# A change to a kernel

A Trainium2 kernel in raw Bass. Each change is traced through the code before it is run; then its result is given, and at the end why.

## The inputs

From the reference program:

~~~python
D_MODEL = 1024
BATCH = 1
SEQ = 256
DEPTH = 2
MEM_LEN = 256
HEAD_DIM = 64
ROPE_THETA = 10000.0
NORM_EPS = 1e-6
BLOCK = 128
SWA_HEADS = 8
SWA_KV_HEADS = 2
SWA_WINDOW = 128
MLA_HEADS = 8
MLA_Q_RANK = 384
MLA_KV_RANK = 256
MLA_NOPE_DIM = 64
MLA_ROPE_DIM = 32
MLA_V_DIM = 64
A_Q = SWA_HEADS * HEAD_DIM
A_KV = SWA_KV_HEADS * HEAD_DIM
EVEN_IN = A_Q + 2 * A_KV + MLA_Q_RANK + MLA_KV_RANK + MLA_ROPE_DIM
EVEN_SPLITS = [A_Q, A_Q + A_KV, A_Q + 2 * A_KV, A_Q + 2 * A_KV + MLA_Q_RANK,
               A_Q + 2 * A_KV + MLA_Q_RANK + MLA_KV_RANK]
EVEN_OUT = SWA_HEADS * HEAD_DIM + MLA_HEADS * MLA_V_DIM
DIL_HEADS = D_MODEL // HEAD_DIM
DIL_PATTERNS = ((128, 1), (512, 4), (2048, 16))
X_HEADS = 4
X_HEAD_DIM = 128
FFN_HIDDEN = -(-8 * D_MODEL // (3 * 256)) * 256
GRID_W = 64
CTX_LEN = 256
EPS = 1e-6
POOL_WINDOWS = (2, 4, 8, 16)
POOL_GROUPS = 4
POOL_GROUP_DIM = D_MODEL // 16
POOL_WIDTH = POOL_GROUPS * POOL_GROUP_DIM
SGU_CHUNK = 128
SGU_HEADS = 4
NA_KH = 8
def setup_inputs(seed=0):
    out = dict(first_inputs(seed))
    for name, value in second_inputs(seed + 1).items():
        if name != "x":
            out[name + "_2"] = value
    return out
def setup_inputs(seed=0):
    import zlib
    import numpy as np
    out = dict(_drawn_inputs(seed))
    spreads = {}
    factors = {'l0_mix_norm': 8.0,
     'l0_sinks': 7.463,
     'l0_q_norm': 8.0,
     'l0_kv_norm': 8.0,
     'l0_x_norm': 8.0,
     'l0_mem_norm': 8.0,
     'l0_ffn_norm': 6.231,
     'l1_mix_norm': 8.0,
     'l1_x_norm': 8.0,
     'l1_mem_norm': 8.0,
     'l1_ffn_norm': 6.571,
     'ctx_2': 21.48,
     'pool_scale_2': 2.708,
     'na_rpb_2': 7.528,
     'c_ctx_2': 8.0}
    for name, (base, spread) in spreads.items():
        noise = np.random.default_rng([zlib.crc32(name.encode()), seed]).standard_normal(out[name].shape)
        drawn = base * np.exp(spread * noise) if base else spread * noise
        out[name] = jnp.asarray(drawn.astype(out[name].dtype))
    for name, factor in factors.items():
        out[name] = (out[name] * factor).astype(out[name].dtype)
    return out
~~~

## The kernel

This version passes the check below. Parts that the changes do not touch are left out, as marked.

~~~python
from contextlib import ExitStack
import numpy as np
import concourse.bass as bass
from concourse import mybir
F32 = mybir.dt.float32
F32R = mybir.dt.float32r
I32 = mybir.dt.int32
ACT = mybir.ActivationFunctionType
ALU = mybir.AluOpType
AX = mybir.AxisListType
P = 128
D = 1024
KD = D // P
S = 256
# ... lines 15 to 17 left out
SWA_H, MLA_H, DIL_H, X_H, NA_H = 8, 8, 16, 4, 8
FFN1 = 2816
FFN2 = 4096
BANK = 512
# ... lines 22 to 24 left out
CONST_COLS = {}
# ... lines 26 to 33 left out
VEC_A = [("l0_mix_norm", 8), ("l0_x_norm", 8), ("l0_mem_norm", 8), ("l0_ffn_norm", 8),
# ... lines 35 to 41 left out
        at = base
# ... lines 43 to 47 left out
def constants():
    c = np.zeros((P, NCONST), np.float32)
    def put(name, a):
        lo, hi = CONST_COLS[name]
# ... lines 52 to 88 left out
    spread = np.zeros((P, 4, P))
# ... lines 90 to 93 left out
def masks():
# ... lines 95 to 103 left out
    return np.ascontiguousarray(m.reshape(P, 3 * BANK)).astype(np.float32)
def pool_matrices():
    t = np.arange(S)
    a = np.zeros((4, S, S))
    for g, w in enumerate((2, 4, 8, 16)):
        lo, hi = np.clip(t - w // 2, 0, S), np.clip(t + w - w // 2, 0, S)
        inside = (t[:, None] >= lo[None, :]) & (t[:, None] < hi[None, :])
        a[g] = inside / (hi - lo)[None, :] - np.eye(S)
    a = a.reshape(4, NB, P, S).transpose(2, 1, 0, 3)
    return np.ascontiguousarray(a.reshape(P, NB * 4 * S)).astype(np.float32)
def build(nc, A, out):
    vcol = vec_columns()
    ctx = ExitStack()
    with ctx:
        def sb(name, shape, dt=F32):
            return ctx.enter_context(nc.sbuf_tensor(name, shape, dt))
        def sem(name):
            return ctx.enter_context(nc.semaphore(name))
        XC = sb("resid", [P, KD, 2 * S])
# ... lines 123 to 128 left out
        BIAS = sb("bias", [P, NB, NA_H, S])
        MASK = sb("mask", [P, 3 * BANK])
        CST = sb("cst", [P, NCONST])
        ROPE = sb("rope", [P, 4, S])
        SM = sb("scores", [P, 4, BANK])
        RSTD = sb("rstd", [P, 2 * S])
        PT = sb("probs_t", [P, 2, 2, BANK])
        VEC = sb("vec", [P, 256])
        MODC = sb("mod", [P, 96, 2])
        MGAIN = sb("mgain", [P, 2, KD, 2])
        SILC = sb("silc", [P, KD, 32])
        SINK = sb("sink", [P, 2, SWA_H])
        STAT = sb("stat", [P, 6, 8])
# ... lines 142 to 150 stand in the diff
        RROW2 = bass.AP(tensor=RROW.tensor, offset=RROW.offset, ap=[list(RROW.ap[0]), [0, 2], [1, S]])
        SKEW = nc.dram_tensor("skew", [2, 120, 64, 127], F32, kind="Internal").ap()
        def const(name, rows=P):
            lo, hi = CONST_COLS[name]
            return CST[0:rows, lo:hi]
        ident, ones = const("ident"), const("ones")
        row_of_two = [bass.AP(tensor=ident.tensor, offset=ident.offset + e, ap=[[ident.ap[0][0], 2], [0, 64]])
                      for e in range(2)]
        def view(t, base, shape, p0=0, p1=P):
# ... lines 160 to 167 left out
            return bass.AP(tensor=t[:].tensor, offset=p0 * n + base, ap=[[n, p1 - p0]] + dims)
        TMP = view(PT, 2 * BANK, (2, BANK))
        def wk(base, *shape, **kw):
            return view(WK, base, shape, **kw)
        class Pair:
            def __init__(self, high, low):
                self.high, self.low = high, low
            def tokens(self, lo, hi):
                return Pair(self.high[:, :, lo:hi], self.low[:, :, lo:hi])
            def tiles(self, lo, hi):
                return Pair(self.high[:, lo:hi, :], self.low[:, lo:hi, :])
# ... lines 179 to 244 left out
        def part(src, base, n, at=0):
# ... lines 246 to 361 left out
        pieces, raw_at, landed, after, arrivals = {}, {}, {}, {}, []
# ... lines 363 to 383 left out
        def two_blocks(q, k, mask, v, dst, dv, h, sink=None, past=False):
            lo = 64 * (h % 2) if dv == 64 else 0
# ... lines 386 to 453 left out
        root_done = sem("root_done")
        gain_done = sem("gain_done")
        spread_done = sem("spread_done")
        val_done = sem("val_done")
# ... lines 458 to 536 left out
        def _(pe):
            st = {"phase": 0, "acc": 0, "unit": 0, "split": 0, "task": 0, "sq": 0, "freed": 0, "store": 0,
                  "pair": 0, "rope": 0, "spread": 0, "steps": 0}
            mm = nc.tensor.matmul
# ... lines 541 to 619 left out
            def turned(w, cols, src, kt, T, M=P, ready=None):
# ... lines 621 to 669 left out
            def columns():
# ... lines 671 to 675 left out
                for c in range(4):
                    ins = nc.tensor.transpose(cols_bank[p][:, P * c:P * c + P], RSTD[:, P * c:P * c + P], ident)
                ins.then_inc(cols_full, 1)
            def late_rows(q):
# ... lines 680 to 682 left out
                for s in range(vectors(q)):
                    for j in range(4):
                        ins = mm(PSO[32 * j:32 * j + 32, S * s:S * s + S], ones[:, 0:32],
                                 mod_sum(q, s)[:, S * j:S * j + S], start=True, stop=True)
                ins.then_inc(mod_summed, 1)
            def late_columns(q):
# ... lines 689 to 691 left out
                for c in range(2 * vectors(q)):
                    ins = nc.tensor.transpose(PSS[1][:, P * c:P * c + P], RSTD[:, P * c:P * c + P], ident)
# ... lines 694 to 702 left out
            def mean_square(sq, nt, T, busy=0):
                b, w = bank(), T // 4
                for k in range(nt):
                    if k == nt - 2:
                        keep_busy(busy, PSO)
                    st["sq"] += 1
                    pe.wait_ge(sq_done, st["sq"])
                    for j in range(4):
# ... lines 711 to 716 stand in the diff
                st["spread"] += 1
                pe.wait_ge(root_done, st["spread"])
                for j in range(4):
                    ins = mm(dst[:, to + w * j:to + w * j + w], sel[:, P * j:P * j + P], RSTD[:, at:at + w],
                             start=True, stop=True)
                if column:
                    for j in range(4):
                        lo = w * (j % 2)
                        ins = mm(dst[lo:lo + w, T + j // 2:T + j // 2 + 1], RSTD[:, at:at + w], sel[:, P * j:P * j + 1],
                                 start=True, stop=True)
                ins.then_inc(spread_done, 1)
            def keep_busy(n, spare):
                for _ in range(n):
                    nc.tensor.transpose(spare[:, 0:P], ident, ident)
            def copied(g):
                pe.wait_ge(acc_free[g % 4], g // 4 + 1)
            def rotate(raw, rot, name, g):
                copied(g)
                for r in raw:
# ... lines 736 to 739 left out
                    for j in range(r.shape[1]):
                        ins = mm(b[p0:p0 + n, S * j:S * j + S], rot[p0:p0 + n, p0:p0 + n], r[:, j, :],
                                 start=True, stop=True)
                    ins.then_inc(acc_full, 1)
            def attention(tasks, mods=0, lead=None, tail=None, keys=None, ropes=None, late=None, busy={}):
# ... lines 745 to 748 left out
                def scores(j):
# ... lines 750 to 752 left out
                    for n in range(2):
                        for e in range(2):
                            q, k, at = tasks[2 * j + e]["scores"][n]
                            ins = mm(PSS[e][:, at:at + k.shape[1]], q, k, start=True, stop=True)
# ... lines 757 to 768 left out
                def output(j):
# ... lines 770 to 774 left out
                    for n in range(kb):
                        for e in range(2):
                            t = tasks[2 * j + e]
                            lo, dv, c = t["at"]
                            v, at, w, to = t["sums"][n]
# ... lines 780 to 785 left out
                pe.wait_ge(rope_done, turned_by if ropes is None else ropes)
# ... lines 787 to 848 left out
            def turn_out(u, g):
# ... lines 850 to 854 left out
                for k in (2 * u, 2 * u + 1):
                    if u == 3:
                        copied(g + k - (KD - 1))
                    for t in range(NB):
                        ins = nc.tensor.transpose(OUT_T[t][k // 4][:, P * (k % 4):P * (k % 4) + P],
                                                  XC[:, k, P * t:P * t + P], ident)
                ins.then_inc(turned_out, 1)
            def last_product(src, step):
                x, far = src.tokens(0, S), src.tokens(S, 2 * S)
                four = [P * j for j in range(4)]
                wa, a = grid(take(4, 512), 4, 512), st["split"] - 1
                turned(wa, four, x, 4, S)
                step()
                wb, b = grid(take(4, 512), 4, 512), st["split"] - 1
                turned(wb, four, x, 4, S)
                step()
                turned(wa, four[0:2], far, 4, S)
                mean_square(sq_half[0], KD, S)
                acc = bank()
                for j in range(2):
                    c = slice(P * (2 + j), P * (3 + j))
# ... lines 876 to 878 left out
                    if j == 0:
                        spread(S)
                ins.then_inc(acc_full, 1)
                split_free[a] = (acc_full, st["acc"])
                turned(wb, four[0:2], far, 4, S)
                late_rows(5)
                turned(wb, four[2:4], far, 4, S)
# ... lines 886 to 897 left out
                    ins.then_inc(acc_full, 1)
            def by_head_tile(n):
# ... lines 900 to 906 stand in the diff
            b = bank()
# ... lines 908 to 916 stand in the diff
                if l == 0:
                    project(1, at_pair, ready=ready)
                    pe.wait_ge(mem_in, 16)
                    turn_in(nat[1])
# ... lines 921 to 927 stand in the diff
                    b = bank()
                    for t in range(NB):
                        c = slice(P * t, P * t + P)
# ... lines 931 to 940 left out
                    for m in range(2):
                        c = slice(P * m, P * m + P)
# ... lines 943 to 945 left out
                        if m == 0:
                            spread(S)
# ... lines 948 to 950 left out
                    rotate(swa_raw, const("rot64"), "swa", st["acc"] - 3)
# ... lines 952 to 954 left out
                    turned(w, [96 * h for h in range(4)], cqn, 3, S, M=96)
                    mean_square(sq_ckv, 2, S)
                    turned(w, [96 * h for h in range(4, 6)], cqn, 3, S, M=96)
                    used()
                    spread(S, at=S)
                    turned(grid(take(3, 192), 3, 192), [0, 96], cqn, 3, S, M=96)
                    used()
                    heads = lambda x, k: x[:, k, :].rearrange("p (h d) -> p h d", h=8)[:, :, 64:128]
                    def mla_lead():
                        wh, wl = w = grid(take(2, 1024), 2, 1024)
                        need(st["store"])
                        turned(w, [P * h for h in range(8)], ckvn, 2, S)
                        rotate(mla_raw, const("rot_mla"), "mla", st["acc"] - 5)
                        for t in range(NB):
                            c = slice(P * t, P * t + P)
# ... lines 970 to 977 left out
                else:
                    out = []
                    for i in range(10):
# ... lines 981 to 983 left out
                        else:
                            values(1)
# ... lines 986 to 992 stand in the diff
                    attention(dil_tasks, MODS, lead=lambda: values(1), tail=heads_product, busy={(1, "scores"): 5, (1, "second"): 6})
                pe.wait_ge(cols_free, st["pair"])
                side_by_side(3, ot)
# ... lines 996 to 1002 stand in the diff
                project(2, ot, m=4, kt=4, ready=by_head_tile(4))
                ready = one_by_one()
# ... lines 1005 to 1009 left out
                for kind, c in ffn_turns:
                    tiles = FFN_CHUNKS[c][1]
                    if kind == "in" and c == 0:
# ... lines 1013 to 1019 stand in the diff
                    if kind == "in":
                        st["store"] += tiles // 2
                        done[c] = st["store"]
                    else:
                        need(done[c])
# ... lines 1025 to 1031 stand in the diff
                            side_by_side(4, hidden(c, S), kt=tiles)
            for l in range(2):
                T = 2 * S if l == 0 else S
                blocks = list(range(T // P))
                if l == 0:
# ... lines 1037 to 1041 left out
                    b = bank()
                    for j, t in enumerate((2, 3)):
                        ins = product(b[:, 256 * j:256 * j + 256],
# ... lines 1045 to 1051 stand in the diff
                    straight(wb, 256, at_pair, KD, [0, 1])
                    split_free[bb] = (acc_full, st["acc"])
                    mean_square(sq_last, KD, S)
# ... lines 1055 to 1064 left out
                if l == 0:
                    spread(S, at=P, dst=PSO, to=0)
# ... lines 1067 to 1071 left out
                for s in range(T // S):
                    b = bank()
                    for i in range(2):
                        for t in range(NB):
                            for e in range(2):
                                g = 2 * i + e
                                ins = mm(b[64 * e:64 * e + 64, S * i:S * i + S], pn[:, NB * s + t, 64 * g:64 * g + 64],
                                         pool_a[:, t, g, :], start=t == 0, stop=t == 1)
                    ins.then_inc(acc_full, 1)
                if l:
                    spread(S, at=S)
                for s in range(T // S):
# ... lines 1084 to 1086 left out
                    for i in range(2):
                        ins = mm(b[:, S * i:S * i + S], wpool[:, i, :], po[:, i, S * s:S * s + S], start=True, stop=True)
                    ins.then_inc(acc_full, 1)
                pe.wait_ge(ln_done, 4 if l == 0 else 6)
                for s in range(T // S):
# ... lines 1092 to 1094 left out
                    for i in range(2):
                        for c in range(NB):
                            for e in range(2):
                                h, at = 2 * i + e, S * i + P * c
                                ins = mm(b[64 * e:64 * e + 64, at:at + P], vs[:, NB * s + c, 64 * h:64 * h + 64],
# ... lines 1100 to 1102 left out
                for i in range(5):
# ... lines 1104 to 1109 left out
                    if i:
                        rotate(na_raw(T)[i - 1:i], const("rot_axial"), f"na{l}",
                               st["acc"] - 1 - (len(banks(2, T)) if i < 2 else 2))
                gates = []
                def gate_tail(stores):
                    gates.append(take(8, P))
                    turned(grid(gates[0], 8, P), [0], at_pair, KD, T)
# ... lines 1117 to 1122 left out
                for src, kt in ((pot(T), 2), (sot(T), 2), (ot_na(T), 4)):
                    for m in range(KD):
# ... lines 1125 to 1129 left out
                        else:
                            w = take(8, P)
                            turned(grid(w, 8, P), [0], at_pair, KD, T)
                        turned(grid(w, kt, P, base=8 * P), [0], src, kt, T)
# ... lines 1134 to 1136 left out
                if l:
                    side_by_side(4, merged(T), ready=lambda k: base + k + 1)
# ... lines 1139 to 1147 stand in the diff
                if l == 0:
                    tables_free.append(st["split"] + 8)
# ... lines 1150 to 1156 left out
                for kind, c in ffn2_turns(T):
                    if kind == "in":
# ... lines 1159 to 1165 left out
                        st["store"] += tiles * T // BANK
# ... lines 1167 to 1186 left out
        def _(pool):
# ... lines 1188 to 1204 left out
            def rope(raw, cosv, name):
                for g, r in zip(rotated[name], raw):
                    pool.wait_ge(acc_full, g + 1)
                    nc.gpsimd.tensor_tensor(r, r, cosv(r), ALU.mult).then_inc(rot_done, 1)
                    st["rot"] += 1
                    pool.wait_ge(rot_done, st["rot"])
            def attention(tasks, lead=None):
                slots, first = prob_slots(tasks), st["task"]
                for n, t in enumerate(tasks):
# ... lines 1214 to 1217 left out
                    nc.gpsimd.tensor_scalar(p, p, STAT[:, n % len(slots), 6:7], None, ALU.mult).then_inc(p_done, 1)
                st["task"] += len(tasks)
            def bias(l):
# ... lines 1221 to 1230 left out
                for i in range(NB * NA_H):
                    pool.wait_ge(w_low, split_pieces[bias_split[l] + i])
                    row = BIAS[:, i // NA_H, i % NA_H, :]
                    nc.gpsimd.tensor_tensor(row, row, win, ALU.add).then_inc(bias_done, 1)
# ... lines 1235 to 1251 left out
        def _(act):
# ... lines 1253 to 1303 left out
            def residual_squares(units, sq, T, gain=None):
# ... lines 1305 to 1307 left out
                for u in range(units):
                    if u < units - 1:
                        split()
                    for i in range(n * u // units, n * (u + 1) // units):
                        g = st["acc"] + i
                        act.wait_ge(acc_free[g % 4], g // 4 + 1)
                        for k in range(KD * i // n, KD * (i + 1) // n):
                            nc.scalar.activation(sq[:, k, 0:T], XC[:, k, 0:T], ACT.Square,
                                                 scale=1.0 if gain is None else gain[:, k:k + 1]).then_inc(sq_done, 1)
                st["acc"] += n
            def half_squares(s, g, k0):
                act.wait_ge(acc_free[g % 4], g // 4 + 1)
                for k in (k0, k0 + 1):
                    nc.scalar.activation(sq_half[s][:, k, :], XC[:, k, S * s:S * s + S], ACT.Square).then_inc(sq_done, 1)
            def gained_highs(units, gain, n=4):
                nc.scalar.activation(SCRATCH[:, st["roots"] % 11:st["roots"] % 11 + 1], EPSC[:], ACT.Sqrt)
                st["roots"] += 1
                for u in range(units):
                    if u < units - 1:
                        split()
                    for i in range(n * u // units, n * (u + 1) // units):
# ... lines 1329 to 1331 left out
                        for k in tiles:
                            st["store"] += 1
                            nc.scalar.activation(at_pair.high[:, k, 0:S], XC[:, k, 0:S], ACT.Copy,
                                                 scale=VEC[:, gain + k:gain + k + 1]).then_inc(high_done, 1)
                        for k in tiles:
                            nc.scalar.activation(sq1[:, k, :], XC[:, k, 0:S], ACT.Square).then_inc(sq_done, 1)
# ... lines 1338 to 1423 left out
            def late_copy(q):
# ... lines 1425 to 1428 left out
                nc.scalar.activation(RSTD[:, 0:n], PSO[:, 0:n], ACT.Copy).then_inc(late_copied, 1)
# ... lines 1430 to 1433 left out
            def modulation_rows(upto):
                while st["pair"] < upto:
# ... lines 1436 to 1438 left out
                    nc.scalar.activation(RSTD[:], pair_bank[p][:], ACT.Copy).then_inc(rows_copied, 1)
# ... lines 1440 to 1448 left out
            nc.scalar.activation(VEC[:, 128:244], b[:, 128:244], ACT.Copy).then_inc(free, 1)
# ... lines 1450 to 1455 left out
            for l in range(2):
                if l == 0:
# ... lines 1458 to 1465 left out
                    nc.scalar.activation(ROOTED, VEC[:, f:f + KD], ACT.Square).then_inc(gain_done, 1)
# ... lines 1467 to 1560 left out
                for kind, c in ffn_turns:
# ... lines 1562 to 1594 left out
                    elif l and (kind, c) == ffn_turns[2]:
                        st["acc"] += 8
                        split(2)
                        for k in range(KD):
                            nc.scalar.activation(sq_ctx[:, k, :], XC[:, k, S:2 * S], ACT.Square).then_inc(sq_done, 1)
# ... lines 1600 to 1604 left out
            for l in range(2):
                T = 2 * S if l == 0 else S
                if l == 0:
# ... lines 1608 to 1611 left out
                    for k in range(KD):
                        nc.scalar.activation(sq_last[:, k, :], XC[:, k, 0:S], ACT.Square).then_inc(sq_done, 1)
# ... lines 1614 to 1678 left out
                for kind, c in ffn2_turns(T):
# ... lines 1680 to 1697 left out
                    else:
                        if l and (kind, c) == ffn2_turns(T)[-1]:
# ... lines 1700 to 1712 left out
                            for j in range(2):
                                y = out_nat[:, 1, BANK * j:BANK * j + BANK]
                                nc.scalar.activation(y, y, ACT.Copy, scale=RCOL[:, 1:2]).then_inc(fin_out, 1)
                                act.wait_ge(fin_out, j + 1)
                                act.dma_start(out[0, P:2 * P, BANK * j:BANK * j + BANK], y).then_inc(out_sem, 16)
# ... lines 1718 to 1746 left out
            act.wait_ge(out_sem, 32)
            assert st["split"] == len(split_ids)
# ... lines 1749 to 1755 stand in the diff
            BIG = 3.0e38
            def link(ins):
                st["chain"] += 1
                ins.then_inc(chain["dve"], 1)
                dve.wait_ge(chain["dve"], st["chain"])
            def bank():
# ... lines 1762 to 1764 left out
                return PSACC[g % 4], acc_free[g % 4]
            def own(free):
                dve.wait_ge(free, (st["acc"] - 1) // 4 + 1)
            def split_piece(s, n):
# ... lines 1769 to 1772 left out
                r, c = raw_at[u, n], slice(w0, w0 + nw)
# ... lines 1774 to 1784 left out
            def tmp_like(i, d):
                return view(PT, BANK * (2 + i % 2), tuple(d.shape[1:]))
            def low():
# ... lines 1788 to 1790 left out
                if shifts is None:
# ... lines 1792 to 1808 left out
            def inverted(T, at=0):
                g = st["acc"]
                st["acc"] += 1
# ... lines 1812 to 1825 stand in the diff
                for n, d in enumerate(dsts):
                    if lead is not None and n == 2:
                        lead()
                    if halfway is not None and 2 * n == len(dsts) + 1:
                        flush()
                        halfway()
# ... lines 1832 to 1839 stand in the diff
                flush()
            def gain_tiles(src, dsts, T, gain, at=0):
                k = 0
                for d in dsts:
# ... lines 1844 to 1862 stand in the diff
                m = 48 * l + 24 * which + 8
                for s in range(1 if l and which else 2):
                    link(V.scalar_tensor_tensor(MGAIN[:, which, :, s], MODC[:, m:m + 8, s], 1.0,
                                                VEC[:, gcol:gcol + 8], ALU.add, ALU.mult))
            def mod_tiles(l, which, dsts, T, s0=0, k=0, hold=False):
                for d in dsts:
                    i = room()
                    t = tmp_like(i, d.high)
# ... lines 1871 to 1878 stand in the diff
                    k += d.high.shape[1]
# ... lines 1880 to 1886 stand in the diff
                    st["store"] += 1
                    dve.wait_ge(high_done, st["store"])
                    V.scalar_tensor_tensor(at_pair.low[:, k, 0:S], XC[:, k, 0:S], VEC[:, gain + k:gain + k + 1],
# ... lines 1890 to 1899 stand in the diff
                                       ALU.mult).then_inc(acc_free[g % 4], 1)
            def memory(l, lo=0, hi=4):
                gain = vcol[f"l{l}_mem_norm"]
                for n, d in list(enumerate(mem_chunks()))[lo:hi]:
                    i = room()
                    t = tmp_like(i, d.high)
                    for j in range(2):
                        k = 2 * n + j
                        ins = V.tensor_scalar(t[:, j, :], memn[:, k, :], VEC[:, gain + k:gain + k + 1], None, ALU.mult)
# ... lines 1909 to 1917 left out
            def modulation(upto):
                while st["mod"] < upto:
# ... lines 1920 to 1923 left out
                    bias = VEC[:, bm:bm + 4]
# ... lines 1925 to 1928 left out
                    V.tensor_tensor(new, new, bass.AP(tensor=bias.tensor, offset=bias.offset,
                                                      ap=[list(bias.ap[0]), list(bias.ap[1]), [0, 2]]), ALU.add)
            late_ops = [(n, i, s) for n, (q, j, kt) in enumerate(late_mods) for i in range(kt) for s in range(vectors(q))]
            def late_op():
                n, i, s = late_ops[st["added"]]
# ... lines 1934 to 1941 left out
                else:
                    dve.wait_ge(mod_added, st["added"] - vectors(q) + 1)
# ... lines 1944 to 1959 left out
            def turned(ins):
                st["turned"] += 1
                ins.then_inc(rope_done, 1)
                dve.wait_ge(rope_done, st["turned"])
            def key_turned():
                b, free = bank()
                V.tensor_tensor(kr_turned[:, 0, :], b[64:96, 0:S], sin_mla(kr)[:, 0, :], ALU.mult).then_inc(free, 1)
# ... lines 1967 to 1972 left out
            def rope(raw, sinv):
                dve.wait_ge(stored, st["store"])
                for i, r in enumerate(raw):
# ... lines 1976 to 1980 left out
                    V.tensor_tensor(tmp, rot, sinv(r), ALU.mult).then_inc(free, 1)
# ... lines 1982 to 1985 left out
            def final_tiles(u):
# ... lines 1987 to 1989 left out
                for t in (1, 0):
# ... lines 1991 to 1993 left out
                    V.tensor_tensor(out_nat[:, t, c], OUT_T[t][u // 2][:, S * (u % 2):S * (u % 2) + S], out_gain[:, c],
                                    ALU.mult).then_inc(fin_y, 1)
            def first_halves(dst):
                for j in range(2):
                    b, free = bank()
                    st["relu"] += 1
                    dve.wait_ge(relu_done, st["relu"])
# ... lines 2001 to 2039 left out
            def attention(tasks, mods=0, lead=None, both=False, between=()):
# ... lines 2041 to 2066 left out
                def inverse(n):
# ... lines 2068 to 2075 left out
                    if both:
                        p = slots[n % len(slots)][:, 0:S]
                        V.tensor_scalar(p, p, stat[:, 6:7], None, ALU.mult).then_inc(p_done, 1)
                    p, c = slots[n % len(slots)][:, S:2 * S], 5 + t["nq"]
                    V.tensor_scalar(p, p, stat[:, c:c + 1], None, ALU.mult).then_inc(p_done_dve, 1)
# ... lines 2081 to 2116 left out
            def angle(i):
                if i == 0:
                    dve.wait_ge(const_in, 32)
                    link(V.tensor_copy(posf, SM[:, 2, 0:S].bitcast(I32)))
                f = const("freq64" if i < 2 else "freq_mla")
                ang = ROPE[:, i, :]
                quarter = 0.25 if i % 2 else 0.0
                link(V.tensor_scalar(ang, posf, f, None, ALU.mult))
                link(V.tensor_scalar(turns, ang, float(1 / (2 * np.pi)), quarter, ALU.mult, ALU.add))
                link(V.tensor_scalar(turns, turns, MAGIC, None, ALU.add))
                link(V.tensor_scalar(turns, turns, MAGIC, None, ALU.subtract))
                for c in (C1, C2, C3):
                    link(V.scalar_tensor_tensor(ang, turns, -c, ang, ALU.mult, ALU.add))
                if i % 2:
                    link(V.tensor_scalar(ang, ang, float(np.pi / 2), None, ALU.add))
                link(V.tensor_scalar(ang, ang, 3.1415925, -3.1415925, ALU.min, ALU.max))
                if i == 3:
                    V.tensor_copy(STAT[:, 0, 0:1], ROPE[:, 0, 0:1]).then_inc(angles, 1)
            for k in range(KD):
                g = st["acc"] + k // 2
                dve.wait_ge(acc_free[g % 4], g // 4 + 1)
                V.tensor_tensor(sq_x[:, k, :], XC[:, k, 0:S], XC[:, k, 0:S], ALU.mult).then_inc(sq_done, 1)
            st["acc"] += 5
            for l in range(2):
# ... lines 2141 to 2147 stand in the diff
                    angle(0)
                    split()
# ... lines 2150 to 2161 left out
                    V.tensor_scalar(SINK[:, 1, :], SINK[:, 0, :], -1.0, None, ALU.mult)
                    st["acc"] += 8
                    rstd(S)
# ... lines 2165 to 2173 left out
                    rstd(S, S)
# ... lines 2175 to 2214 left out
                gain = vcol[f"l{l}_ffn_norm"]
# ... lines 2216 to 2223 left out
                for kind, c in ffn_turns:
                    tiles = FFN_CHUNKS[c][1]
                    if kind == "in":
                        for m in range(0, tiles, 2):
# ... lines 2228 to 2235 left out
                            V.tensor_tensor(gate, gate, RROW2, ALU.mult).then_inc(gate_scaled, 1)
                            split()
                            dve.wait_ge(gated, st["sig"])
                            link(V.tensor_tensor(gate, gate, RROW2, ALU.mult))
# ... lines 2240 to 2243 left out
                            V.tensor_tensor(up, raw_gate, up, ALU.mult).then_inc(val_done, 1)
# ... lines 2245 to 2248 left out
                    else:
# ... lines 2250 to 2252 left out
                        if l and (kind, c) == ffn_turns[2]:
                            f = vcol["final_norm"]
                            mod_gain(0, 0)
                            link(V.tensor_tensor(MGAIN[:, 0, :, 0], MGAIN[:, 0, :, 0], VEC[:, f:f + KD], ALU.mult))
                        raw = l == 0 and (kind, c) == ffn_turns[-1]
                        for m in banks(8, S):
# ... lines 2259 to 2262 left out
                            if raw and m[0]:
                                gained_low([m[0] - 2, m[0] - 1], vcol["l1_mix_norm"])
# ... lines 2265 to 2271 stand in the diff
                        if raw:
                            gained_low([KD - 2, KD - 1], vcol["l1_mix_norm"])
            split()
            for l in range(2):
# ... lines 2276 to 2282 stand in the diff
                    inverted(S, P)
                else:
# ... lines 2285 to 2290 left out
                for b in range(nb):
                    link(V.bn_stats(BN[:, b, 0:6], vs[:, b, :]))
                    V.bn_aggr(BN[:, b, 6:8], BN[:, b, 0:6]).then_inc(bn_done, 1)
                dve.wait_ge(ln_root, l + 1)
                link(V.reciprocal(BN[:, 0:nb, 8], BN[:, 0:nb, 8]))
                for b in range(nb):
                    V.tensor_scalar(vs[:, b, :], vs[:, b, :], BN[:, b, 6:7], BN[:, b, 8:9], ALU.subtract,
                                    ALU.mult).then_inc(ln_done, 1)
                if l == 0:
                    split()
                    f = vcol["final_norm"]
                    spreaded()
                    for k in range(KD):
                        ins = V.scalar_tensor_tensor(XC[:, k, 0:S], XC[:, k, 0:S], VEC[:, f + k:f + k + 1], PSO[:, 0:S],
                                                     ALU.mult, ALU.mult)
                    link(ins)
# ... lines 2307 to 2312 left out
                for s in range(T // S):
# ... lines 2314 to 2316 left out
                    V.tensor_scalar(t[:, 0, :], b[:, 0:S], VEC[:, ps:ps + 1], None, ALU.mult)
                    V.tensor_scalar(t[:, 1, :], b[:, S:2 * S], VEC[:, ps + 1:ps + 2], None, ALU.mult).then_inc(free, 1)
                    pending.append((i, pot(T).tokens(S * s, S * s + S), None))
                if l:
                    spreaded()
                    mod_tiles(1, 0, mem_chunks()[0:2], S, 1, 0)
                for s in range(T // S):
# ... lines 2324 to 2326 left out
                    V.tensor_tensor(TMP[:, i % 2, :].rearrange("p (a n) -> p a n", a=2),
                                    b[:, 0:BANK].rearrange("p (a n) -> p a n", a=2),
                                    u_t(T)[:, :, c], ALU.mult).then_inc(free, 1)
# ... lines 2330 to 2343 left out
                for b3 in range(3):
                    for m in range(KD):
# ... lines 2346 to 2357 left out
                        V.tensor_tensor(tmp if b3 else y, SM[:, i % 2, 0:T], b[:, 0:T], ALU.mult).then_inc(free, 1)
# ... lines 2359 to 2381 left out
                for kind, c in ffn2_turns(T):
                    if kind == "in":
                        for m in range(0, tiles, 2):
# ... lines 2385 to 2393 left out
                            for n in banks(2, T) if l == 0 else ():
                                b, free = bank()
                                st["relu"] += 1
                                dve.wait_ge(relu_done, st["relu"])
# ... lines 2398 to 2449 left out
            for j in range(2):
# ... lines 2451 to 2453 left out
                V.tensor_scalar(y, y, RCOL[:, 0:1], None, ALU.mult).then_inc(fin_half, 1)
            assert st["split"] == len(split_ids)
        @block.sync
        def _(sp):
            def rows(name):
                return A[name][0].rearrange("(b p) d -> p b d", p=P)
            def small_tables(l):
# ... lines 2461 to 2463 left out
                for g in range(4):
                    lo = 64 * (g % 2)
                    sp.dma_start(wpool[lo:lo + 64, g // 2, lo:lo + 64], A["w_pool_2"][l, g]).then_inc(b2_in, 16)
# ... lines 2467 to 2492 left out
            row = sum(first[:[v for v, r in VEC_A].index("final_g_2")])
# ... lines 2494 to 2520 left out
~~~

## The check

Each version is built for the chip and then run in the instruction-level simulator with its race detector on. The run must end, and the outputs must be finite and agree with the reference within bounds. A version can fail by a data race, a semaphore race, a deadlock, NaN or inf, wrong values, a read of memory that it has not written, or a refusal by the build. The simulator fills memory that was never written with NaN and refuses most reads of bytes that still belong to an earlier tile.

## Change 1, to the kernel above

~~~diff
--- before.py
+++ after.py
@@ -142,9 +142,10 @@
         EPSC = sb("eps", [P, 1])
         BN = sb("bn", [P, 4, 10])
         PSACC = [ctx.enter_context(nc.psum_tensor(f"acc{i}", [P, BANK], F32)) for i in range(4)]
-        PSS = [ctx.enter_context(nc.psum_tensor(f"pss{i}", [P, BANK], F32)) for i in range(2)]
-        PST = ctx.enter_context(nc.psum_tensor("pst", [P, BANK], F32))
-        PSO = ctx.enter_context(nc.psum_tensor("pso", [P, BANK], F32))
+        PSB = ctx.enter_context(nc.psum_tensor("psb", [P, 4 * BANK], F32))
+        PSS = [PSB[:, 0:BANK], PSB[:, BANK:2 * BANK]]
+        PST, PSO = PSB[:, 2 * BANK:3 * BANK], PSB[:, 3 * BANK:4 * BANK]
+        IDLE = PSO[:, 3 * P:4 * P]
         SCRATCH = VEC[:, 117:128]
         ROOTED, EPS2, RCOL = VEC[:, 244:252], VEC[:, 252:253], VEC[:, 253:255]
         RROW = SM[:, 2, 0:S]
@@ -711,6 +712,19 @@
                         ins = mm(b[32 * j:32 * j + 32, 0:w], ones[:, 0:32], sq[:, k, w * j:w * j + w],
                                  start=k == 0, stop=k == nt - 1)
                 ins.then_inc(acc_full, 1)
+            def spread_four(T, at=0, column=False):
+                w, sel = T // 4, const("spread")
+                st["spread"] += 1
+                pe.wait_ge(root_done, st["spread"])
+                for j in range(4):
+                    q, to = slice(32 * j, 32 * j + 32), BANK * j + at // 4
+                    ins = mm(PSB[:, to:to + w], sel[q, P * j:P * j + P], RSTD[q, at:at + w], start=True, stop=True)
+                if column:
+                    for j in range(4):
+                        lo = w * (j % 2)
+                        ins = mm(PST[lo:lo + w, T + j // 2:T + j // 2 + 1], RSTD[:, at:at + w], sel[:, P * j:P * j + 1],
+                                 start=True, stop=True)
+                ins.then_inc(spread_done, 1)
             def spread(T, at=0, dst=PST, to=None, column=False):
                 w, sel = T // 4, const("spread")
                 to = at if to is None else to
@@ -900,7 +914,7 @@
                 base = st["store"] - n
                 return lambda k: base + k + 1
             pe.wait_ge(ident_in, 16)
-            keep_busy(6, PSO)
+            keep_busy(6, IDLE)
             pe.wait_ge(x_in, 16)
             turn_in(nat[0])
             pe.wait_ge(first_in, 16 * FIRST)
@@ -908,9 +922,9 @@
             nc.tensor.transpose(b[:, 0:117], raw_vec[0:117, 0, :], ident[0:117, 0:117])
             nc.tensor.transpose(b[:, 128:244], raw_vec[0:116, 1, :], ident[0:116, 0:116]).then_inc(acc_full, 1)
             mean_square(sq_x, KD, S)
-            keep_busy(8, PSO)
-            spread(S)
-            keep_busy(14, PSO)
+            keep_busy(8, IDLE)
+            spread_four(S)
+            keep_busy(14, PSACC[st["acc"] % 4])
             for l in range(2):
                 ready = one_by_one() if l else by_tile(S)
                 st["store"] += 4
@@ -921,7 +935,7 @@
                     project(1, at_pair)
                     mean_square(sq_x, KD, S)
                     project(1, at_pair)
-                    spread(S, at=S)
+                    spread_four(S, at=S)
                     pe.wait_ge(ctx_in, 16)
                     turn_in(nat[2])
                     wh, wl = w = grid(take(8, 160), 8, 160)
@@ -986,7 +1000,7 @@
                         if i == 0:
                             mean_square(sq1, KD, S)
                         elif i == 1:
-                            spread(S, column=True)
+                            spread_four(S, column=True)
                         else:
                             rotate(dil_raw[i - 2:i - 1], const("rot64"), "dil", out[i - 2])
                     values(1)
@@ -996,7 +1010,7 @@
                 project(1, at_pair.tokens(S, 2 * S))
                 mean_square(sq1, KD, S)
                 project(1, at_pair.tokens(S, 2 * S))
-                spread(S)
+                spread_four(S)
                 values(1, blocks=(2, 3))
                 project(2, at_pair, ready=by_tile(S))
                 attention(x_tasks, lead=lambda: values(1, blocks=(2, 3)), keys=st["acc"] - 2, busy={(2, "turn"): 15})
@@ -1013,7 +1027,7 @@
                         side_by_side(1, at_pair, ready=ready)
                         mean_square(sq1, KD, S)
                         side_by_side(1, at_pair)
-                        spread(S)
+                        spread_four(S)
                         side_by_side(tiles - 2, at_pair)
                     elif kind == "in":
                         side_by_side(tiles, at_pair)
@@ -1025,7 +1039,7 @@
                         if l and (kind, c) == ffn_turns[-2]:
                             mean_square(sq_ctx, KD, S)
                             project(1, hidden(c, S), kt=tiles)
-                            spread(S, at=S)
+                            spread_four(S, at=S)
                             project(3, hidden(c, S), kt=tiles)
                             st["store"] += 4
                         else:
@@ -1045,7 +1059,7 @@
                                       [((at_pair.high[:, k, P * t:P * t + P], at_pair.low[:, k, P * t:P * t + P]),
                                         (wb[0][:, k, :], wb[1][:, k, :])) for k in range(KD)])
                         if j == 0:
-                            spread(S)
+                            spread_four(S)
                     ins.then_inc(acc_full, 1)
                     straight(wa, 256, at_pair, KD, [0, 1], by_tile(S))
                     split_free[a] = (acc_full, st["acc"])
@@ -1139,9 +1153,9 @@
                 else:
                     project(4, merged(T), T, ready=lambda k: base + k + 1)
                 mean_square(sq2 if T == 2 * S else sq1, KD, T, busy=5)
-                keep_busy(12 if T == 2 * S else 8, PSO)
-                spread(T)
-                keep_busy(24 if T == 2 * S else 14, PSO)
+                keep_busy(12 if T == 2 * S else 8, IDLE)
+                spread_four(T)
+                keep_busy(28 if T == 2 * S else 18, PSACC[st["acc"] % 4])
                 ready = by_tile(T)
                 tiles = 2048 // T
                 done = {}
@@ -1749,7 +1763,7 @@
         @block.vector
         def _(dve):
             st = {"phase": 0, "chain": 0, "acc": 0, "task": 0, "rot": 0, "sig": 0, "split": 0, "store": 0, "mod": 0,
-                  "relu": 0, "turned": 0, "spread": 0, "added": 0, "known": 0}
+                  "relu": 0, "turned": 0, "spread": 0, "added": 0, "known": 0, "four": None}
             go = lambda: fence(dve, st)
             V = nc.vector
             pending = []
@@ -1812,14 +1826,24 @@
                 dve.wait_ge(acc_free[g % 4], g // 4 + 1)
                 w = T // 4
                 V.reciprocal(RSTD[:, at:at + w], RSTD[:, at:at + w]).then_inc(root_done, 1)
-            def spreaded():
+            def row(lo, n):
+                if st["four"] is None:
+                    return PST[:, lo:lo + n]
+                at, w = st["four"]
+                b, a = PSB[:], (lo - at) // w
+                return bass.AP(tensor=b.tensor, offset=b.offset + BANK * a + at // 4,
+                               ap=[list(b.ap[0]), [BANK, n // w], [1, w]])
+            def like(x):
+                return x if st["four"] is None else x.rearrange("p (q c) -> p q c", c=st["four"][1])
+            def spreaded(four=None):
+                st["four"] = four
                 st["spread"] += 1
                 dve.wait_ge(spread_done, st["spread"])
-            def rstd(T, at=0):
+            def rstd(T, at=0, four=False):
                 inverted(T, at)
-                spreaded()
+                spreaded((at, T // 4) if four else None)
             def norm(src, dsts, T, gain, at=0, halfway=None):
-                rstd(T, at)
+                rstd(T, at, True)
                 norm_tiles(src, dsts, T, gain, at, halfway)
             def norm_tiles(src, dsts, T, gain, at=0, halfway=None, lead=None):
                 k = 0
@@ -1832,8 +1856,8 @@
                     i = room()
                     t = tmp_like(i, d.high)
                     for j in range(d.high.shape[1]):
-                        ins = V.scalar_tensor_tensor(t[:, j, :], src[:, k, 0:T], VEC[:, gain + k:gain + k + 1],
-                                                     PST[:, at:at + T], ALU.mult, ALU.mult)
+                        ins = V.scalar_tensor_tensor(like(t[:, j, :]), like(src[:, k, 0:T]),
+                                                     VEC[:, gain + k:gain + k + 1], row(at, T), ALU.mult, ALU.mult)
                         k += 1
                     ins.then_inc(val_done, 1)
                     pending.append((i, d, None))
@@ -1844,19 +1868,19 @@
                     i = room()
                     t = tmp_like(i, d.high)
                     for j in range(d.high.shape[1]):
-                        ins = V.scalar_tensor_tensor(t[:, j, :], src[:, k, 0:T], VEC[:, gain + k:gain + k + 1],
-                                                     PST[:, at:at + T], ALU.mult, ALU.mult)
+                        ins = V.scalar_tensor_tensor(like(t[:, j, :]), like(src[:, k, 0:T]),
+                                                     VEC[:, gain + k:gain + k + 1], row(at, T), ALU.mult, ALU.mult)
                         k += 1
                     ins.then_inc(val_done, 1)
                     pending.append((i, d, None))
             def plain_norm(src, dst, gain=None, at=0):
-                rstd(S, at)
+                rstd(S, at, True)
                 for k in range(KD):
                     if gain is None:
-                        ins = V.tensor_tensor(dst[:, k, :], src[:, k, 0:S], PST[:, at:at + S], ALU.mult)
+                        ins = V.tensor_tensor(like(dst[:, k, :]), like(src[:, k, 0:S]), row(at, S), ALU.mult)
                     else:
-                        ins = V.scalar_tensor_tensor(dst[:, k, :], src[:, k, 0:S], VEC[:, gain + k:gain + k + 1],
-                                                     PST[:, at:at + S], ALU.mult, ALU.mult)
+                        ins = V.scalar_tensor_tensor(like(dst[:, k, :]), like(src[:, k, 0:S]),
+                                                     VEC[:, gain + k:gain + k + 1], row(at, S), ALU.mult, ALU.mult)
                 link(ins)
             def mod_gain(l, which):
                 gcol = vcol[f"norm{which + 1}_g_2"] + 8 * l
@@ -1871,8 +1895,9 @@
                     parts = [(k + j, j, s) for j in range(d.high.shape[1]) for s in range(T // S)]
                     for kk, j, s in parts:
                         c, x = slice(S * s, S * s + S), slice(S * (s + s0), S * (s + s0) + S)
-                        ins = V.scalar_tensor_tensor(t[:, j, c], XC[:, kk, x], MGAIN[:, which, kk, s + s0:s + s0 + 1],
-                                                     PST[:, x], ALU.mult, ALU.mult)
+                        ins = V.scalar_tensor_tensor(like(t[:, j, c]), like(XC[:, kk, x]),
+                                                     MGAIN[:, which, kk, s + s0:s + s0 + 1], row(S * (s + s0), S),
+                                                     ALU.mult, ALU.mult)
                     ins.then_inc(val_done, 1)
                     pending.append((i, d, [(j, slice(S * s, S * s + S),
                                             MODC[:, 48 * l + 24 * which + kk, s + s0:s + s0 + 1]) for kk, j, s in parts]))
@@ -1880,7 +1905,7 @@
                 if not hold:
                     flush()
             def mod_norm(l, which, T):
-                rstd(T)
+                rstd(T, four=True)
                 mod_tiles(l, which, norm_chunks(T), T)
             def gained_low(m, gain):
                 for k in m:
@@ -1890,10 +1915,10 @@
                                            at_pair.high[:, k, 0:S].bitcast(F32), ALU.mult, ALU.subtract)\
                         .then_inc(stored, 1)
             def rooted_row(column=False):
-                spreaded()
+                spreaded((0, S // 4))
                 if column:
                     link(V.tensor_copy(RCOL, PST[:, S:S + 2]))
-                link(V.tensor_copy(RROW, PST[:, 0:S]))
+                link(V.tensor_copy(like(RROW), row(0, S)))
             def times_row(dst, g, scale=1.0):
                 dve.wait_ge(acc_full, g + 1)
                 V.scalar_tensor_tensor(dst, PSACC[g % 4][:].rearrange("p (a n) -> p a n", a=2), scale, RROW2, ALU.mult,
@@ -2141,7 +2166,7 @@
                 if l == 0:
                     inverted(S)
                     split_piece(0, 0)
-                    spreaded()
+                    spreaded((0, S // 4))
                     norm_tiles(XC, norm_chunks(S), S, vcol["l0_mix_norm"], lead=lambda: split_piece(0, 1))
                     st["split"] += 1
                     split()
@@ -2265,7 +2290,7 @@
                             if m[0] < 6 or (kind, c) != ffn_turns[-1]:
                                 split()
                             if early and m[0] == 2:
-                                spreaded()
+                                spreaded((S, S // 4))
                             if early and m[0] >= 2:
                                 n = m[0] // 2 - 1
                                 mod_tiles(0, 0, mem_chunks()[n:n + 1 if n < 2 else 4], S, 1, 2 * n)
@@ -2276,7 +2301,7 @@
                 T = 2 * S if l == 0 else S
                 if l == 0:
                     st["acc"] += 1
-                    rstd(S)
+                    rstd(S, four=True)
                     mod_tiles(0, 0, norm_chunks(S), S)
                     split(2)
                     st["acc"] += 3
~~~

### Trace

1. The diff, in order.
 - PSUM: `pss0`, `pss1`, `pst`, `pso` become one `psb` of 4*512 fp32 columns. `PSS`, `PST`, `PSO` become slices of it, and `IDLE` is PSO columns 384..511.
 - New `spread_four`: block j goes to bank j of PSB at column `at // 4`, with K cut to partitions 32j..32j+31; `column` still writes PST.
 - `keep_busy` before a spread uses IDLE; after a spread it uses `PSACC[st["acc"] % 4]`.
 - Eight `spread` calls become `spread_four`; five `spread` calls stay.
 - DVE: state `"four"`, helpers `row` and `like`, a flag on `rstd` and `spreaded`, and reshaped operands in five consumers.

2. Space and addresses. Four PSACC banks plus 4*512*4 = 8192 bytes make 16 KiB per partition, the same eight banks as before. Each block matmul of `spread_four` writes w columns from 512j + at//4. With T=256, at=256: 64 columns from 512j+64. With T=512, at=0: 128 columns from 512j. None leaves its bank, so the one-bank rule holds.

3. Operands of the cut matmul. For j=3: `sel[96:128, 384:512]`, `RSTD[96:128, at:at+w]`, out [128, w]. K=32 and both operands start at partition 96; the Trainium skill (TensorE page) lists 0/32/64/96 as row starts. Does dropping the other 96 rows lose a term? `mean_square` writes token block j to partitions 32j..32j+31, so the old full-K product could yield block j for every row only if selector j picks quadrant j. The selector's filling lines are left out; the passing result forces this reading.

4. Row tiles and banks. The Trainium skill (PSUM page) warns that different row tiles must not write one bank at once. Row tile 32j writes bank j alone. The `column` products after them use K=128, and so does the `keep_busy` before them; each overlaps every row strip. Their PSUM columns also differ: 256..257 against 0..63, and 384..511 against 0..127. All of them use `start=True` or are transposes, so a cleared bit harms no open sum among these writes.

5. DVE addressing. `row(lo, n)` builds offset `BANK * a + at // 4` with dims [512, n//w], [1, w].
 - S at 0: w=64, a=0, shape [128,4,64].
 - `four=(S, 64)`, lo=256: a=0, columns 64..127; `spread_four(S, at=S)` wrote exactly those.
 - T=512, s=1: w=128, lo=256, a=2, two banks of 128, so tokens 256..511.
 `like` splits 256 columns as (4,64) or (2,128), matching output and input. The advanced-details page states that one instruction may read several PSUM banks. Only one tensor input is in PSUM, `RROW` included.

6. Pairing of the two sides. Is any reader in the wrong layout?
 - PE four: start; memory at S; dil with column; x norm; FFN c==0; ctx at S; second-part first norm; second-part T norm.
 - DVE four: `spreaded((0, S // 4))`; `plain_norm`; `rooted_row(column)`; `norm`; `rooted_row`; `spreaded((S, S // 4))`; `rstd(S, four=True)`; `mod_norm`.
 - PE plain: `last_product`; cq; ckv at S; PSO at P; `if l: spread(S, at=S)`.
 - DVE plain: `rstd(S)`, `rstd(S, S)`, the final-gain `spreaded()`, the `if l: spreaded()`, with one for `last_product` in lines left out.
 A plain `spreaded()` resets `four` to None, so ckv and the `if l` tiles read PST again. Some call sites are left out, but the counts agree.

7. Overwriting while DVE still reads. The memory spread sits in PST columns 64..127, and the cq spread writes PST 0..255. Can it land early? It waits for `root_done` at its own count, and that increment is the reciprocal issued after `plain_norm` finished, whose last instruction is linked with a wait. The same test fits `spread(S, at=P, dst=PSO, to=0)` over the first-norm rows in PSO 0..63: DVE issues `mod_tiles(0, 0, norm_chunks(S), S)` before `inverted(S, P)`, and DVE is FIFO. Closed by `pe.wait_ge(root_done, st["spread"])`.

8. New neighbours in PSS and PSO. Does attention write them while DVE reads a spread? The x norm is followed by `project(2, at_pair, ready=by_tile(S))`, which needs every stored tile before `attention(x_tasks`. For dil, `rooted_row` precedes DVE's rope work and attention waits `rope_done`. In the other direction, the spreads of the dil, x, FFN c==0 and second-part norms wait for roots of squares of the residual, which exist only after attention outputs were read from PSO and projected. DVE's score reads lie earlier in that chain.

9. Late modulation uses PSO (`late_rows`) and PSS[1] (`late_columns`). `late_copy` writes the RSTD that every norm with a spread also needs, so the PSO read and the PE read of RSTD must already be ordered before a later root. `last_product`, which interleaves `late_rows(5)`, keeps the plain PST spread. The placement of the other late calls, and of the DVE read of PSS[1], is left out; no printed line shows a conflict.

10. `keep_busy` on an accumulator bank without a wait. At the start: g 0..3 are the turned x, g=4 the vectors, g=5 the mean square, so next is 6, bank 2. Its last reader was for g=2. DVE waits `acc_free[g % 4], g // 4 + 1` before squaring tiles 4 and 5, and PE waits for all eight `sq_done`. Bank 2 is therefore free.
 In the second part, `residual_squares` waits acc_free for all n projection banks (n=8 for T=512). After the mean-square bank, the next index reuses projection bank n-3, which is among them. The next real `bank()` user on PE starts with a clearing matmul behind these transposes, and MATMULs complete in order.

11. `mean_square(..., busy=5)` still writes PSO columns 0..127, before that norm's spread. Earlier PSO readers (attention output, final-gain rows) feed the residual being squared or precede on DVE. After the spread no busy work touches PSB, which the move to PSACC achieves.

12. AP forms. Printed uses slice PSS, PST and PSO; slicing an AP works as it does for `IDLE` and `at_pair`. A left-out use through `view`, which takes only `.tensor`, would lose the offset; none is printed.

13. Weighing. No fault follows from the printed lines. The riskiest new access is the unguarded `keep_busy` on `PSACC[st["acc"] % 4]`, closed by the `acc_free` waits behind `sq_done`. Next is PE reuse of PSS and PSO, closed by `root_done` and the tile waits. The forecast is a pass, with residual doubt on the left-out late-modulation lines.

Verdict before the run: it passes the check (chance of passing: 77 in 100).

### Result

The version passed the check.

## Why change 1 passed

A near version failed with a data race:

~~~text
PsumBankConflict: PSUM bank conflict (core 0): DVE READ(psb) and the earlier PE WRITE(psb) both use PSUM bank 7, partitions 0-31, and nothing orders them: the earlier instruction is PE instruction #82 and engine DVE is only synchronized with PE instructions through #68.
Prior Instruction I-147 :  PE Matmult out=[dt.float32@psb_set+1920:[[2048, 128], [1, 128]]] in=[dt.float32@cst_set:[[1922, 128], [1, 128]], dt.float32@cst_set:[[1922, 128], [1, 128]]] start_tensor_calc=True stop_tensor_calc=True is_transpose=True tile_size=(128, 128) tile_position=(0, 0) 
[cut]
~~~

From that version to this one:

~~~diff
--- before.py
+++ after.py
@@ -925,5 +925,5 @@
             keep_busy(8, IDLE)
             spread_four(S)
-            keep_busy(14, IDLE)
+            keep_busy(14, PSACC[st["acc"] % 4])
             for l in range(2):
                 ready = one_by_one() if l else by_tile(S)
@@ -1156,5 +1156,5 @@
                 keep_busy(12 if T == 2 * S else 8, IDLE)
                 spread_four(T)
-                keep_busy(28 if T == 2 * S else 18, IDLE)
+                keep_busy(28 if T == 2 * S else 18, PSACC[st["acc"] % 4])
                 ready = by_tile(T)
                 tiles = 2048 // T
~~~

The place where it could most easily have broken is the idle work issued right after `spread_four`. Block 3 of the rows now lies in the fourth bank of `psb`, and the vector engine reads it through `row` while the tensor engine runs ahead. Idle transposes there must stay out of `psb`; `keep_busy(14, PSACC[st["acc"] % 4])` and its second-part twin do that.

The near version kept `IDLE` in both places. Its message shows a PE transpose (`is_transpose=True`, both inputs from `cst`) writing `psb` at column 1920 = 3*512 + 384, which is `IDLE`, in bank 7, against a DVE read of `psb`. DVE had synchronized with PE only through #68 and the write was #82: 14 instructions later, the count of `keep_busy(14, ...)`, so likely its last transpose. Different columns do not help: the Trainium skill's PSUM page makes a collision a matter of bank and quadrant.

The `IDLE` calls before a spread stay safe because the spread's increment follows them in PE order and DVE waits for it in `spreaded`.

The accumulator bank is free: before each of these spreads the squares whose `sq_done` PE counts were issued behind `acc_free` waits covering that bank. In the old kernel the rows lay in `PST` and idle work in `PSO`, separate banks.

On a chip. No chip run of this version is shown, and a pass in the simulator leaves that open.

The trace in hindsight. The forecast was right. Step 10 decided it, with step 11's "After the spread no busy work touches PSB". Step 10's recount holds: indices 0 to 5 are used, 6 is next, bank 2; with T = 512 the next index falls on projection bank n-3 = 5 of 8.

Step 4 holds: its "each overlaps every row strip" speaks of the K=128 `column` products and idle transposes, and the four cut products, which each hold one strip, write separate banks. No printed line shows a step of the trace to be false.

Step 6 rested on left-out call sites, step 9 on unseen late calls, step 3 on the unprinted selector, and step 12 on unprinted `view` uses. The pass settles those doubts for the simulator.

To carry over. When a result read by another engine is spread over more PSUM banks, check every write the tensor engine issues after the signalling increment, filler transposes included, by bank and quadrant rather than by column.
